# A change to a kernel

A Trainium2 kernel in Tile for eight cores. Each change is traced through the code before it is run; then its result is given, and at the end why.

## The inputs

From the reference program:

~~~python
D_MODEL = 1024
BATCH = 1
SEQ = 512
DEPTH = 2
GRID_W = 64
CTX_LEN = 256
N_MIXERS = 2
FF_HIDDEN = 2816
RW_HEAD = 64
RW_HEADS = D_MODEL // RW_HEAD
DECAY_LORA = 64
AAA_LORA = 64
GATE_LORA = 160
HY_N_FILT = 2
HY_BANDS = 16
HY_EMB = 2 * HY_BANDS + 1
HY_HID = 64
HY_FAST_DECAY = 0.3
HY_SLOW_DECAY = 1.5
HY_TARGET = 1e-2
NORM_EPS = 1e-6
GN_EPS = 64e-5
N_RWKV = (DEPTH + N_MIXERS - 1) // N_MIXERS
N_HYENA = DEPTH // N_MIXERS
kernel_name = 'hybrid_rwkv7_hyena_diffusion_block'
F32 = jnp.float32
_first_inputs = setup_float32
~~~

The reference program's inputs, by name, type and shape, before any split over the cores:

~~~text
x: bfloat16 [1, 512, 1024]
c: bfloat16 [1, 1024]
ctx: bfloat16 [1, 256, 1024]
c_ctx: bfloat16 [1024]
mod_w: bfloat16 [2, 1024, 9216]
mod_b: bfloat16 [2, 9216]
norm_g: bfloat16 [2, 3, 1024]
ffn_w_gu: bfloat16 [2, 2, 1024, 5632]
ffn_w_down: bfloat16 [2, 2, 2816, 1024]
rw_mix: bfloat16 [1, 6, 1024]
rw_w_rkv: bfloat16 [1, 3, 1024, 1024]
rw_w_o: bfloat16 [1, 1024, 1024]
rw_w0: bfloat16 [1, 2, 1024]
rw_w1: bfloat16 [1, 2, 1024, 64]
rw_w2: bfloat16 [1, 2, 64, 1024]
rw_a0: bfloat16 [1, 2, 1024]
rw_a1: bfloat16 [1, 2, 1024, 64]
rw_a2: bfloat16 [1, 2, 64, 1024]
rw_g1: bfloat16 [1, 1024, 160]
rw_g2: bfloat16 [1, 160, 1024]
rw_k_k: bfloat16 [1, 1024]
rw_k_a: bfloat16 [1, 1024]
rw_r_k: bfloat16 [1, 16, 64]
rw_ln_g: bfloat16 [1, 1024]
rw_ln_b: bfloat16 [1, 1024]
hy_w_in: bfloat16 [1, 1024, 3072]
hy_conv_w: bfloat16 [1, 3, 3072]
hy_conv_b: bfloat16 [1, 3072]
hy_f_w1: bfloat16 [1, 33, 64]
hy_f_b1: bfloat16 [1, 64]
hy_f_freq: bfloat16 [1, 2, 64]
hy_f_w2: bfloat16 [1, 64, 64]
hy_f_b2: bfloat16 [1, 64]
hy_f_w3: bfloat16 [1, 64, 2048]
hy_deltas: bfloat16 [1, 2, 1024]
hy_bias: bfloat16 [1, 2, 1024]
hy_w_out: bfloat16 [1, 1024, 1024]
final_g: bfloat16 [1024]
~~~

## The kernel

This version passes the check below. Parts that the changes do not touch are left out, as marked.

~~~python
import math
from contextlib import ExitStack
import ml_dtypes
import numpy as np
import concourse.bass as bass
from concourse import mybir
BF = mybir.dt.bfloat16
F16 = mybir.dt.float16
F32 = mybir.dt.float32
ALU = mybir.AluOpType
ACT = mybir.ActivationFunctionType
AX = mybir.AxisListType
# ... lines 13 to 17 left out
LEVELS = (2, 4, 8, 16, 32)
def input_shard_spec():
    last3 = (None, None, A8)
    return {
        "x": last3,
        "ctx": last3,
        "ffn_w_down": (None, None, A8, None),
        "final_g": (A8,),
        "rw_w_rkv": (None, None, None, A8),
        "rw_w_o": last3,
# ... lines 28 to 31 left out
        "rw_g2": last3,
# ... lines 33 to 37 left out
        "hy_deltas": last3,
        "hy_bias": last3,
        "hy_w_out": last3,
    }
def _constants():
# ... lines 43 to 53 left out
    for n in range(2):
# ... lines 55 to 57 left out
        cols.append(("maskM%d" % n, np.concatenate([lt, le64, lt, le64, low], 1)))
# ... lines 59 to 61 left out
    cols.append(("m1", np.concatenate([m1, m1], 1)))
    cols.append(("eye2", np.concatenate([eye, eye], 1)))
    for n in range(2):
        for s in LEVELS:
            colset = [q for q in range(128) if ((q % 64) // s) % 2 == n]
            m = np.zeros((128, 64), np.float32)
            for j, q in enumerate(colset):
                m[:, j] = ((hd == q // 64) & (tok // (2 * s) == (q % 64) // (2 * s))
                           & ((tok // s) % 2 == 1 - n))
            cols.append(("maskT%d_%d" % (n, s), m))
    rst = np.ones((128, 512), np.float32)
    rst[:, ::64] = 0.0
    cols.append(("rst", rst))
    off, o = {}, 0
    for k, v in cols:
        off[k] = (o, v.shape[1])
        o += v.shape[1]
    cb = np.concatenate([np.asarray(v, np.float32) for _, v in cols], 1).astype(ml_dtypes.bfloat16)
# ... lines 80 to 92 left out
    return (cb, off, cf, np.ascontiguousarray(fwd).astype(np.float16),
            np.ascontiguousarray(inv).astype(np.float16), eye.astype(np.float16))
def kernel(tc, ins, outs):
# ... lines 96 to 99 left out
    d_cb = nc.inline_tensor(cb_np, name="c_bf")
    d_cf = nc.inline_tensor(cf_np, name="c_f32")
    d_fwd = nc.inline_tensor(fwd_np, name="c_fwd")
    d_inv = nc.inline_tensor(inv_np, name="c_inv")
# ... lines 104 to 113 left out
    wk = wctx.enter_context(tc.sbuf_pool(name="wk", bufs=1))
    wk2 = wctx.enter_context(tc.sbuf_pool(name="wk2", bufs=2))
    def bank(name, shape=(128, 512), dt=F32):
        return ps.tile(list(shape), dt, name=name, tag="b")
    pid = nc.sync.partition_id()
# ... lines 119 to 121 left out
    cb = cons.tile([128, cb_np.shape[1]], BF, name="cb")
    cf = cons.tile([128, 132], F32, name="cf")
    eh = cons.tile([128, 128], F16, name="eh")
    def C(k):
        o, n = coff[k]
        return cb[:, o:o + n]
# ... lines 128 to 135 left out
    nc.scalar.dma_start(out=cb[:, 0:194], in_=d_cb[:, 0:194])
    nc.scalar.dma_start(out=pk[0:8, :], in_=ins["c"].rearrange("o (r c) -> (o r) c", c=128))
    nc.scalar.dma_start(out=pk[8:16, :], in_=ins["c_ctx"].rearrange("(r c) -> r c", c=128))
    own = bass.ds(pid * 128, 128)
    nc.sync.dma_start(out=pk[16:34, :],
                      in_=ins["mod_b"][:, :].rearrange("l (i q) -> (l i) q", q=1024)[:, own])
    nc.sync.dma_start(out=pk[34:40, :], in_=ins["norm_g"][:, :, :].rearrange("l i c -> (l i) c")[:, own])
    mw = {}
# ... lines 144 to 149 stand in the diff
            touch(mw[(l, i)][0:1, 0, 0:1], after)
            nc.sync.dma_start(
                out=mw[(l, i)][:],
                in_=ins["mod_w"][l, :, bass.ds(i * 1024 + pid * 128, 128)].rearrange("(k p) c -> p k c", p=128))
    load_mod(0, 0, 2)
    nc.scalar.dma_start(out=cf[:], in_=d_cf[:, 0:132])
    def load_vectors():
# ... lines 157 to 165 left out
        nc.sync.dma_start(out=pk2[50:59, :], in_=ins["hy_conv_w"][0].rearrange("j (i q) -> (j i) q", q=1024)[:, own])
        nc.sync.dma_start(out=pk2[59:62, :], in_=ins["hy_conv_b"][0].rearrange("(i q) -> i q", q=1024)[:, own])
        nc.sync.dma_start(out=pk2[112:118, :], in_=ins["rw_mix"][0][:, own])
    ffn_w = {}
    wts2 = None
    def load_ffn(l, i, part=None, after=None):
        if part in (None, 0):
            pool = wts2 if (l, i) == (1, 0) else wts
            gu = pool.tile([128, 8, 2, 352], BF, name="gu%d%d" % (l, i), tag="gu", bufs=1)
            dn = pool.tile([128, 3, 1024], BF, name="dn%d%d" % (l, i), tag="dn", bufs=1)
            ffn_w[(l, i)] = (gu, dn)
        gu, dn = ffn_w[(l, i)]
        for h in range(2):
            if part in (None, h):
                touch(gu[0:1, 0, h, 0:1], after)
                nc.sync.dma_start(
# ... lines 182 to 190 stand in the diff
    def ring(shape, dt, name):
        return comm.tile(shape, dt, name=name, tag="rx", bufs=5)
    def vcol(i):
        return vec[:, i:i + 1] if i < 40 else vec[:, 128 + i:129 + i]
    def allgather(out_ap, in_ap, pattern):
        with tc.collective(replica_groups=GROUPS, shared_outs=[out_ap], sems=1) as cc:
# ... lines 197 to 206 left out
    def rpow(dst, src_ap, n, mul, add, op1=ALU.add):
        tmp = small.tile([128, 16], F32, name="rp", tag="rp")
        if op1 == ALU.add:
            v.tensor_scalar(tmp[:, 0:n], src_ap, float(mul), float(add), ALU.mult, ALU.add)
        else:
            v.tensor_scalar(tmp[:, 0:n], src_ap, float(add), None, ALU.max)
        g.tensor_tensor(dst, tmp[:, 0:n], mh[:, 0:n], ALU.pow)
# ... lines 214 to 238 stand in the diff
        t_.transpose(xp[:, j * 128:(j + 1) * 128], xt[:, j, :], ident)
    v.tensor_copy(x[:], xp[:, 0:768])
    def stat(xcols, n, dst, nm, split=False):
        sq = small.tile([128, 512], BF, name="sq" + nm, tag="sq", bufs=2)
        s.activation(sq[:, 0:n], xcols, ACT.Square)
        pb = bank("ss" + nm)
        for j in range(n // 128):
            t_.matmul(pb[:, j:j + 1], sq[:, j * 128:(j + 1) * 128], C("ones")[:, 0:1], start=True, stop=True)
        if split:
            m = n // 128
            v.tensor_copy(dst[:, 0:m], pb[:, 0:m])
            v.tensor_tensor(dst[:, m:2 * m], pb[:, 0:m], dst[:, 0:m], ALU.subtract)
        else:
            v.tensor_copy(dst, pb[:, 0:n // 128])
# ... lines 253 to 285 left out
    def compute_mod(l, i0, i1):
        pb = bank("mod%d%d" % (l, i0))
        for i in range(i0, i1):
            for k in range(8):
                t_.matmul(pb[:, i * 4:i * 4 + 4], mw[(l, i)][:, k, :], sc[:, k, :], start=(k == 0), stop=(k == 7))
        hl = small.tile([128, 9, 2], F32, name="mhl%d%d" % (l, i0), tag="mhl")
        pv = pb[:, 0:36].rearrange("p (i w) -> p i w", w=4)
        v.tensor_tensor(hl[:, i0:i1, :], pv[:, i0:i1, 0:2],
                        vec[:, 16 + 9 * l + i0:16 + 9 * l + i1].unsqueeze(2).to_broadcast([128, i1 - i0, 2]), ALU.add)
        v.tensor_tensor(mod[l][:, i0:i1, :], hl[:, i0:i1, :], pv[:, i0:i1, 2:4], ALU.add)
# ... lines 296 to 299 left out
    def Acol(l, i, w):
        return Avec[:, l * 3 + i, w:w + 1]
    def mcol(l, i, w):
        return mod[l][:, i, w:w + 1]
    gate = cons.tile([128, 16], F32, name="gate")
    rs0 = gather_stat([(x[:, 512:768], 256), (x[:, 0:512], 512)], "s0")
    compute_mod(0, 0, 2)
    compute_A(0, 0)
    load_ffn(0, 0, 1, after=rs0[0:1, 0:1])
# ... lines 309 to 312 left out
    SEG = {"c": (512, 256, 1), "l0": (0, 256, 0), "l1": (256, 256, 0)}
    rsb_c = rs_bank(rs0, 0, 256, "c")
    rsb_l = rs_bank(rs0, 2, 512, "l")
    h0 = {}
    for seg in ("c", "l0", "l1"):
        o, n, w = SEG[seg]
        hs = comm.tile([128, 256], F16, name="h0s" + seg, tag="h0s", bufs=2)
        src = rsb_c if seg == "c" else rsb_l[:, o:o + 256]
        make_h(hs[:], x[:, o:o + n], src, n, Acol(0, 0, w), mcol(0, 0, w), seg)
        hr = ring([128, 8, 256], F16, "h0r" + seg)
# ... lines 323 to 336 stand in the diff
    def mod_d(i0, i1):
        compute_mod(1, i0, i1)
    def mod_e():
        for i in range(3):
            compute_A(1, i)
        v.tensor_scalar(gate[:, 6:8], mod[1][:, 2, :], 0.5, None, ALU.mult)
        v.tensor_scalar(gate[:, 8:10], mod[1][:, 5, :], 1.0, None, ALU.mult)
        v.tensor_scalar(gate[:, 10:12], mod[1][:, 8, :], 0.5, None, ALU.mult)
    MT = ((0, 128), (128, 128), (256, 96))
    def ffn_tail(hid, dn, n, dt, seg, nm, gcol):
        o = SEG[seg][0]
        snd = comm.tile([128, 8, 256], dt, name="as" + nm, tag="as", bufs=2)
        for d in range(8):
            pd = bank("pd" + nm)
            for m, (m0, mn) in enumerate(MT):
                t_.matmul(pd[:, 0:n], dn[0:mn, m, d * 128:(d + 1) * 128], hid[0:mn, m, 0:n],
# ... lines 353 to 357 left out
            if d % 3 == 2:
                yield
        rcv = ring([128, 8, 256], dt, "ar" + nm)
        alltoall(rcv[:], snd[:])
        yield
        pr = bank("pr" + nm)
        idt = eh[:] if dt == F16 else ident
# ... lines 365 to 370 stand in the diff
        gu, dn = ffn_w[(0, 0)]
        hr = h0[seg]
        hid = ffnp.tile([128, 3, 256], F16, name="hid0" + seg, tag="hid")
        for m, (m0, mn) in enumerate(MT):
            pg, pu = bank("pg" + seg), bank("pu" + seg)
            for k in range(8):
                t_.matmul(pg[0:mn, 0:n], gu[:, k, 0, m0:m0 + mn], hr[:, k, :], start=(k == 0), stop=(k == 7))
            for k in range(8):
                t_.matmul(pu[0:mn, 0:n], gu[:, k, 1, m0:m0 + mn], hr[:, k, :], start=(k == 0), stop=(k == 7))
            sg = ffnp.tile([128, 256], F32, name="sg0" + seg, tag="sg0")
            s.activation(sg[0:mn, :], pg[0:mn, 0:n], ACT.Silu)
            v.scalar_tensor_tensor(hid[0:mn, m, :], sg[0:mn, :], 1.0 / 16, pu[0:mn, 0:n], ALU.mult, ALU.mult)
            hids[(seg, m)] = hid[0:1, m, 0:1]
            yield
        w = SEG[seg][2]
        if seg == "c":
            mod_b()
        yield from ffn_tail(hid, dn, n, F16, seg, "0" + seg, gate[:, w:w + 1])
    wrkv = rwp.tile([128, 3, 8, 128], BF, name="wrkv")
    wl = rwp.tile([128, 8, 2, 2, 64], BF, name="wl")
    wg1 = rwp.tile([128, 8, 160], BF, name="wg1")
    w2p = rwp.tile([128, 2, 2, 128], BF, name="w2p")
    wg2 = rwp.tile([128, 2, 128], BF, name="wg2")
    wo = rwp.tile([128, 8, 128], BF, name="wo")
# ... lines 395 to 424 stand in the diff
        t_.transpose(vp2[:, 0:128], pk2[:], ident)
        v.tensor_copy(vec[:, 128:256], vp2[:, 0:128])
        w = vec[:, 128:256]
        v.tensor_scalar(dcol[:, 0:2], w[:, 41:43], 0.5, None, ALU.mult)
        v.tensor_scalar(dcol[:, 2:4], w[:, 43:45], 0.5, None, ALU.mult)
        v.tensor_scalar(dcol[:, 4:5], w[:, 46:47], 0.5, None, ALU.mult)
# ... lines 431 to 433 left out
    def shift_mix(seg_o, n, rsb, w, which, nm):
# ... lines 435 to 437 left out
        v.tensor_scalar(h[:, 0:n], t1[:, 0:n], Acol(0, 1, w), mcol(0, 3, w), ALU.mult, ALU.add)
        return h
    def shifted(h, n, lat, nm):
        sh = wk2.tile([128, 512], F32, name="sh" + nm, tag="sh", bufs=1)
        if lat:
# ... lines 443 to 458 left out
    def mix_gather(h, sh, n, which, nm):
        xs = comm.tile([128, 512], F16, name="xs" + nm + which, tag="xs", bufs=2)
        v.scalar_tensor_tensor(xs[:, 0:n], sh[:, 0:n], vcol(112 + MIX[which]), h[:, 0:n], ALU.mult, ALU.add)
        xr = comm.tile([128, 8, 512], F16, name="xr" + nm + which, tag="xr", bufs=2)
# ... lines 463 to 473 left out
    def time_mix(lat):
        n = 512 if lat else 256
        nt = n // 128
        nch = n // 64
        nm = "L" if lat else "C"
        o = 0 if lat else 512
        w = 0 if lat else 1
# ... lines 481 to 483 left out
        sh = shifted(h, n, lat, nm)
        R = {}
        ALIAS = {"la": "lw", "et": "hh", "et2": "sh", "ksq": "e1", "th": "tg", "hs0": "kf", "hs1": "nb"}
        T = lambda name, dt=F16: wk2.tile([128, 512], dt, name=name + nm, tag=ALIAS.get(name, name), bufs=1)
        xr = mix_gather(h, sh, n, "w", nm)
        pb = proj(lambda k: wl[:, k, 0, :, :].rearrange("p d r -> p (d r)"), xr, n, "w" + nm)
# ... lines 490 to 492 left out
        for d in range(2):
            pb = bank("w2" + nm)
            t_.matmul(pb[:, 0:n], w2p[:, 0, d, :], lw[:, 0:n], start=True, stop=True)
            th = T("th", F32)
            s.activation(th[:, 0:n], pb[:, 0:n], ACT.Tanh, bias=dcol[:, d:d + 1], scale=0.5)
            sv = T("s%d" % d, F32)
            v.tensor_scalar(sv[:, 0:n], th[:, 0:n], 1.0, None, ALU.add)
            cv = T("c%d" % d, F32)
            v.tensor_tensor_scan(cv[:, 0:n], C("rst")[:, 0:n], sv[:, 0:n], 0.0, ALU.mult, ALU.add)
            sS.append(sv)
            cum.append(cv)
        xr = mix_gather(h, sh, n, "k", nm)
        pb = proj(lambda k: wrkv[:, 1, k, :], xr, n, "k" + nm)
        kk_ = T("k")
        s.activation(kk_[:, 0:n], pb[:, 0:n], ACT.Copy)
        kkr = T("kkr", F32)
        v.tensor_scalar(kkr[:, 0:n], pb[:, 0:n], vcol(45), None, ALU.mult)
        ksq = T("ksq", BF)
        s.activation(ksq[:, 0:n], kkr[:, 0:n], ACT.Square)
        xr = mix_gather(h, sh, n, "a", nm)
        pb = proj(lambda k: wl[:, k, 1, :, :].rearrange("p d r -> p (d r)"), xr, n, "a" + nm)
        la = T("la")
        s.activation(la[:, 0:n], pb[:, 0:n], ACT.Copy)
        ta = []
        for d in range(2):
            pb = bank("a2" + nm)
            t_.matmul(pb[:, 0:n], w2p[:, 1, d, :], la[:, 0:n], start=True, stop=True)
            tv = T("ta%d" % d)
            s.activation(tv[:, 0:n], pb[:, 0:n], ACT.Tanh, bias=dcol[:, 2 + d:3 + d], scale=0.5)
            ta.append(tv)
# ... lines 523 to 527 left out
        v.tensor_copy(kss[:, 0:2 * nt], pb[:, 0:2 * nt])
        rpow(rk[:, 0:2 * nt], kss[:, 0:2 * nt], 2 * nt, 1.0, 1e-24, ALU.max)
        full = small.tile([128, 4, 128], F32, name="rkf" + nm, tag="rsf", bufs=2)
        v.tensor_copy(full[:, 0:nt, :].rearrange("p j (h q) -> p (j h) q", h=2),
                      rk[:, 0:2 * nt].unsqueeze(2).to_broadcast([128, 2 * nt, 64]))
        pb = bank("kb" + nm)
        bcast_rows(pb, [full[:, j, :] for j in range(nt)])
        kk = T("kk")
        v.tensor_tensor(kk[:, 0:n], kkr[:, 0:n], pb[:, 0:n], ALU.mult)
        xr = mix_gather(h, sh, n, "v", nm)
        pb = proj(lambda k: wrkv[:, 2, k, :], xr, n, "v" + nm)
        vv = T("v")
        s.activation(vv[:, 0:n], pb[:, 0:n], ACT.Copy)
        rr = gg = None
        if lat:
            xr = mix_gather(h, sh, n, "r", nm)
            pb = proj(lambda k: wrkv[:, 0, k, :], xr, n, "r" + nm)
            rr = T("r")
# ... lines 546 to 549 left out
            for q in range(2):
                qn = GQ[q]
                pb = bank("pjg" + nm)
                for k in range(8):
                    t_.matmul(pb[0:qn, 0:n], wg1[:, k, q * 128:q * 128 + qn], xr[:, k, 0:n], start=(k == 0), stop=(k == 7))
                tg = T("tg", F32)
                s.activation(tg[0:qn, 0:n], pb[0:qn, 0:n], ACT.Tanh, scale=0.5)
                hs = T("hs%d" % q)
                v.tensor_scalar(hs[0:qn, 0:n], tg[0:qn, 0:n], 0.5, 0.5, ALU.mult, ALU.add)
                sg.append(hs)
            pb = bank("g2" + nm)
            for q in range(2):
                t_.matmul(pb[:, 0:n], wg2[0:GQ[q], q, :], sg[q][0:GQ[q], 0:n], start=(q == 0), stop=(q == 1))
            gg = T("g")
            s.activation(gg[:, 0:n], pb[:, 0:n], ACT.Copy)
        kd, Pe = [], []
        u0 = 2 if lat else 0
        nu = nch // 4
        for d in range(2):
            f = T("kf")
            v.tensor_scalar(f[:, 0:n], ta[d][:, 0:n], dcol[:, 4:5], dcol[:, 5:6], ALU.mult, ALU.add)
            q = T("kd%d" % d)
            v.tensor_tensor(q[:, 0:n], f[:, 0:n], kk_[:, 0:n], ALU.mult)
            kd.append(q)
# ... lines 574 to 580 left out
            Pe.append(pe)
            e1, e2, e3 = T("e1", BF), T("e2", BF), T("e3", BF)
            tmp = T("et", F32)
            if d == 0:
# ... lines 585 to 587 left out
                if lat:
                    s.activation(e2[:, 0:n], cum[d][:, 0:n], ACT.Exp, scale=-KAP)
            else:
# ... lines 591 to 596 left out
                if lat:
                    s.activation(e2[:, 0:n], tm2[:, 0:n], ACT.Exp, scale=-KAP)
            for ui in range(nu):
                u = 1 + d if not lat else 2 * d + ui
                a0 = ui * 256
                for hh in range(2):
                    pp = slice(hh * 64, hh * 64 + 64)
                    V4 = lambda ap: ap[pp, a0:a0 + 256].rearrange("p (c q) -> p c q", q=64)
                    v.tensor_tensor(AR[u][pp, :, hh * 64:hh * 64 + 64], V4(kk), V4(e3), ALU.mult)
                    v.tensor_tensor(BK[u][pp, 0, :, hh * 64:hh * 64 + 64], V4(nb), V4(e1), ALU.mult)
                    v.tensor_tensor(BK[u][pp, 1, :, hh * 64:hh * 64 + 64], V4(kd[d]), V4(e1), ALU.mult)
                if lat:
                    F4 = lambda ap: ap[:, a0:a0 + 256].rearrange("p (c q) -> p c q", q=64)
                    v.tensor_tensor(AR[u][:, :, 128:192], F4(rr), F4(e2), ALU.mult)
        VT = []
        for ui in range(nu):
            vd = VD[ui + (1 if lat else 0)]
            for hh in range(2):
                pp = slice(hh * 64, hh * 64 + 64)
                g.tensor_copy(vd[pp, :, hh * 64:hh * 64 + 64],
                              vv[pp, ui * 256:ui * 256 + 256].rearrange("p (c q) -> p c q", q=64))
            vt = wk2.tile([128, 4, 192], BF, name="VT%d" % ui + nm, tag="VT", bufs=3)
            for hq in range(2):
                pb = bank("vt" + nm)
                for q in range(2):
                    c = hq * 2 + q
                    t_.matmul(pb[:, q * 192:q * 192 + 192], vd[:, c, :], eh_ii, start=True, stop=True)
                s.activation(vt[:, hq * 2:hq * 2 + 2, :], pb[:, 0:384].rearrange("p (a b) -> p a b", b=192), ACT.Copy)
            VT.append(vt)
        tm = dict(U={}, Pe=Pe, VT=VT, rr=rr, gg=gg, vv=vv, kd=kd, nu=nu, nch=nch)
        pairs = [[(0, 0), (1, 1)], [(0, 1), (1, 0)]] if lat else [[(0, 0), (1, 0)]]
        fill = iter(())
        for pi, pair in enumerate(pairs):
            todo = [(q, wkv_unit(2 * q[0] + q[1] if lat else 1 + q[0], q[0], VT[q[1]], lat, q[1], nm)) for q in pair]
            while todo:
                nxt = []
                for q, gen in todo:
                    try:
                        next(gen)
                        nxt.append((q, gen))
                    except StopIteration as e:
# ... lines 638 to 643 stand in the diff
            yield
        return tm
    def scan(tm, steps, nch, nm):
        for i in steps:
            for d in range(2):
                ch = i if d == 0 else nch - 1 - i
# ... lines 650 to 652 left out
            yield
    def run(gen, others=(), ratio=1):
        while True:
            try:
                next(gen)
            except StopIteration as e:
                return e.value
            for o in others:
                for _ in range(ratio):
                    next(o, None)
    eh_ii = None
    ehii = cons.tile([128, 192], F16, name="ehii")
# ... lines 665 to 668 left out
    def wkv_unit(u, d, vt, lat, ui, nm0):
        nm = nm0 + "%d%d" % (d, ui)
        ar, bk = AR[u], BK[u]
        Mt = ring([128, 4, 512], BF, "Mt" + nm)
        mk = C("maskM%d" % d)
        wA = 192 if lat else 128
        for c in range(4):
# ... lines 676 to 679 left out
            if lat:
# ... lines 681 to 688 left out
        yield
# ... lines 690 to 692 left out
            for c in range(4):
                t_.matmul(pb[:, c * 128:(c + 1) * 128], bk[:, q, c, :], ident, start=True, stop=True)
            s.activation(BT[:, q, :, :], pb[:].rearrange("p (c q) -> p c q", q=128), ACT.Copy)
        W0 = wk2.tile([128, 4, 128], BF, name="W0" + nm, tag="W0", bufs=2)
        pb = bank("w0" + nm)
        for c in range(4):
# ... lines 699 to 704 stand in the diff
        for q, Msrc in ((0, MabT), (1, Mab)):
            v.tensor_tensor(XZ[:, :, q, :], Msrc, m1[:, 0:1, :].to_broadcast([128, 4, 128]), ALU.mult)
        v.tensor_tensor(XZ[:].rearrange("p c z q -> p c (z q)"), XZ[:].rearrange("p c z q -> p c (z q)"),
                        C("eye2").unsqueeze(1).to_broadcast([128, 4, 256]), ALU.add)
        yield
        sl = 0
        slot_ctr[d] += 1
        for i, lv in enumerate(LEVELS):
            last = i == len(LEVELS) - 1
            Tm = TT[(d, sl, i)]
            cs = lambda ap, two: ap.rearrange("p (b two s) -> p b two s", two=2, s=lv)[:, :, two, :]
            pb = bank("T" + nm)
            for c in range(4):
                t_.matmul(pb[:, c * 64:c * 64 + 64].rearrange("p (b s) -> p b s", s=lv), MabT[:, c, :],
                          cs(XZ[:, c, 1, :], d), start=True, stop=True)
            v.tensor_tensor(
                Tm[:].rearrange("p c (b two s) -> p c b two s", two=2, s=lv)[:, :, :, d, :],
                pb[:, 0:256].rearrange("p (c b s) -> p c b s", c=4, s=lv),
                C("maskT%d_%d" % (d, lv)).rearrange("p (b s) -> p b s", s=lv).unsqueeze(1).to_broadcast([128, 4, 64 // lv, lv]),
                ALU.mult)
            pz = bank("Z" + nm)
            for c in range(4):
                if not last:
                    oX = pz[:, 256 + c * 64:256 + c * 64 + 64].rearrange("p (b s) -> p b s", s=lv)
                    t_.matmul(oX, XZ[:, c, 0, :], cs(Tm[:, c, :], d), start=True, stop=True)
                oZ = pz[:, c * 64:c * 64 + 64].rearrange("p (b s) -> p b s", s=lv)
                t_.matmul(oZ, Tm[:, c, :], cs(XZ[:, c, 0, :], 1 - d), start=True, stop=True)
            XZc = XZ[:].rearrange("p c z (b two s) -> p c z b two s", two=2, s=lv)
            dz = XZc[:, :, 0, :, 1 - d, :]
# ... lines 734 to 739 stand in the diff
        for c in range(4):
            t_.matmul(pb[:, c * 128:(c + 1) * 128], XZ[:, c, 0, :], W0[:, c, :], start=True, stop=True)
        pv = pb[:].rearrange("p (c w q) -> p c w q", w=2, q=64)
        wb = WB[u]
        v.tensor_copy(wb[0:64, :, :, 0, :], pv[0:64])
        s.activation(wb[64:128, :, :, 1, :], pv[64:128], ACT.Copy)
        yield
# ... lines 747 to 754 left out
        if lat:
# ... lines 756 to 761 left out
        if lat:
            if not Y:
                Y["b"] = bank("Y")
                Y["first"] = True
            for c in range(4):
                oY = Y["b"][:, (ui * 4 + c) * 64:(ui * 4 + c) * 64 + 64]
                t_.matmul(oY, wbv(c, 1), MrbT[:, c, :], start=Y["first"], stop=False)
                Y["first"] = False
                t_.matmul(oY, vt[:, c, 0:128], MrkT[:, c, :], start=False, stop=False)
        return dict(G=G, Rh=Rh, BT=BT, Mt=Mt, wbv=wbv)
    def state_step(tm, d, ch, nm):
# ... lines 773 to 776 left out
        first = True
        if ST[d] is not None:
            t_.matmul(pb[:, 0:128], un["G"][:, c, :], ST[d][:], start=True, stop=False)
            first = False
        t_.matmul(pb[:, 0:128], un["BT"][:, 0, c, :], un["wbv"](c, 1), start=first, stop=False)
        t_.matmul(pb[:, 0:128], un["BT"][:, 1, c, :], vt[:, c, 0:128], start=False, stop=True)
        S = wk2.tile([128, 128], BF, name="S%d" % d + nm, tag="S%d" % d, bufs=9)
        if d == 0:
            s.activation(S[:], pb[:, 0:128], ACT.Copy, scale=tm["Pe"][d][:, ch:ch + 1])
        else:
            v.tensor_scalar(S[:], pb[:, 0:128], tm["Pe"][d][:, ch:ch + 1], None, ALU.mult)
        ST[d] = S
# ... lines 789 to 815 stand in the diff
        ui, c = ch // 4, ch % 4
        for d in range(2):
            un = tml["U"][(d, ui)]
            t_.matmul(oY, S_at[d][ch][:], un["Rh"][:, c, :], start=False, stop=(d == 1 and ch == 7))
    def post_wkv():
        n = 512
# ... lines 822 to 848 left out
        rb = T("rb", F16)
# ... lines 850 to 858 left out
        z = T("z", F16)
        v.scalar_tensor_tensor(z[:], y2[:], dcol[:, 8:9], tml["gg"][:], ALU.add, ALU.mult)
        zr = comm.tile([128, 8, 512], F16, name="zr", tag="xr", bufs=2)
        for hq in range(2):
            cs = slice(hq * 256, hq * 256 + 256)
            allgather(zr[:, :, cs], z[:, cs], "R p f -> S p R f")
            po = bank("po")
            for k in range(8):
                t_.matmul(po[:, 0:256], wo[:, k, :], zr[:, k, cs], start=(k == 0), stop=(k == 7))
            v.scalar_tensor_tensor(x[:, cs], po[:, 0:256], gate[:, 2:3], x[:, cs], ALU.mult, ALU.add)
    bones_h = cons.tile([128, 128], F16, name="bonesh")
    v.tensor_copy(bones_h[:], C("bones"))
    post_wkv()
    wctx.close()
    fctx = ExitStack()
    ffnp = fctx.enter_context(tc.sbuf_pool(name="ffnp1", bufs=2))
    wts2 = fctx.enter_context(tc.sbuf_pool(name="wts2", bufs=1))
# ... lines 876 to 882 stand in the diff
    v.tensor_copy(shs[:, 1:2], mcol(1, 0, 0))
    v.tensor_copy(shs[:, 2:3], mcol(1, 3, 0))
    v.tensor_copy(shs[:, 3:4], mcol(1, 6, 0))
    allgather(shr[:], shs[:], "R p f -> S p R f")
    def send_u(seg, A, nm):
        o = SEG[seg][0]
        snd = comm.tile([128, 260], BF, name="us" + nm, tag="us", bufs=2)
        rcv = ring([128, 8, 260], BF, "ur" + nm)
        v.tensor_scalar(snd[:, 0:256], x[:, o:o + 256], A, None, ALU.mult)
        stat(x[:, o:o + 256], 256, snd[:, 256:260], "u" + nm, True)
        allgather(rcv[:], snd[:], "R p f -> S p R f")
        red = small.tile([128, 8], F32, name="red" + nm, tag="red")
        v.tensor_reduce(red[:, 0:2], rcv[:, :, 256:260].rearrange("p r (h n) -> p n r h", h=2), AX.XY, ALU.add)
        rs = small.tile([128, 8], F32, name="rs" + nm, tag="rs")
        rpow(rs[:, 0:2], red[:, 0:2], 2, 1.0 / 1024, EPS)
        pb = rs_bank(rs, 0, 256, nm)
        rsb = ffnp.tile([128, 256], F32, name="rsb" + nm, tag="rsb", bufs=3)
        s.activation(rsb[:], pb[:, 0:256], ACT.Copy)
        return rcv, rsb
    def ffn_bias(l, i, j):
        gu, dn = ffn_w[(l, i)]
        pb = bank("fb")
        for h in range(2):
            for m, (m0, mn) in enumerate(MT):
# ... lines 907 to 915 left out
    def ffn(l, i, seg, ur, bt, gcol, nm):
        gu, dn = ffn_w[(l, i)]
        rcv, rsb = ur
        n = 256
        hid = ffnp.tile([128, 3, 256], BF, name="hid" + nm, tag="hid")
        for m, (m0, mn) in enumerate(MT):
            pg, pu = bank("pg" + nm), bank("pu" + nm)
            for h, pp in ((0, pg), (1, pu)):
                for k in range(8):
                    t_.matmul(pp[0:mn, 0:n], gu[:, k, h, m0:m0 + mn], rcv[:, k, 0:256], start=(k == 0), stop=(k == 7))
            tg = ffnp.tile([128, 256], F32, name="tg" + nm, tag="tgf")
            v.tensor_tensor(tg[0:mn, :], pg[0:mn, 0:n], rsb[0:mn, :], ALU.mult)
            sg = ffnp.tile([128, 256], BF, name="sg" + nm, tag="sgf")
            s.activation(sg[0:mn, :], tg[0:mn, :], ACT.Silu, bias=bt[0:mn, m:m + 1])
# ... lines 930 to 968 stand in the diff
        v.tensor_copy(wf[:, 64:128], fw[0:64, 64:128])
        fc = hyp.tile([64, 8], F32, name="fc")
# ... lines 971 to 978 stand in the diff
        for ly in range(2):
            pb = bank("fm")
            t_.matmul(pb[0:64, :], wmat, src, start=True, stop=True)
            arg = hy2.tile([64, 512], F32, name="farg", tag="P0", bufs=1)
            v.tensor_scalar(arg[:], pb[0:64, :], fc[:, 2 + ly:3 + ly], fc[:, 4 + ly:5 + ly], ALU.mult, ALU.add)
            kq = hy2.tile([64, 512], F32, name="fkq", tag="P1", bufs=1)
# ... lines 985 to 988 left out
            hid = hy2.tile([64, 512], F32 if ly == 0 else F16, name="fhid%d" % ly, tag="P%d" % (2 + ly), bufs=1)
            s.activation(hid[:], arg[:], ACT.Sin)
            src = hid[:]
            wmat = wf[0:64, 64:128]
        ad = hyp.tile([128, 256], F32, name="fad")
        s.activation(ad[:], db[:], ACT.Abs)
        filt = hyp.tile([128, 4, 256], F16, name="filt")
        for j in range(4):
            pb = bank("f3")
            t_.matmul(pb[:, 0:256], hid[0:64, j * 128:(j + 1) * 128], fw[0:64, 128:384], start=True, stop=True)
# ... lines 999 to 1001 left out
        v.tensor_tensor(filt[0:1, 0, :], filt[0:1, 0, :], bi[:], ALU.add)
        H = hyp.tile([128, 8, 256], F16, name="Hs")
        for f in range(8):
            pb = bank("fH")
            for j in range(4):
                t_.matmul(pb[:, 0:256], Fw[:, j, f * 128:(f + 1) * 128], filt[:, j, :], start=(j == 0), stop=(j == 3))
# ... lines 1008 to 1010 left out
    bhy = bank("bhy")
    for i in range(3):
        for k in range(8):
            t_.matmul(bhy[:, i:i + 1], win[:, i, k, :], shr[:, k, 2:3], start=(k == 0), stop=(k == 7))
    bh = hyp.tile([128, 4], F32, name="bh")
    v.tensor_copy(bh[:, 0:3], bhy[:, 0:3])
# ... lines 1017 to 1022 stand in the diff
        v.memset(pp_[:, i, 0:2], 0.0)
        v.memset(pp_[:, i, 514:516], 0.0)
    for hq, q in enumerate(LS):
        rcv, rsb = ur3[q]
        for i in (2, 0, 1):
            pb = bank("hi")
            for k in range(8):
                t_.matmul(pb[:, 0:256], win[:, i, k, :], rcv[:, k, 0:256], start=(k == 0), stop=(k == 7))
            tmp = hy2.tile([128, 256], F32, name="hit", tag="hit")
            v.tensor_tensor(tmp[:], pb[:, 0:256], rsb[:], ALU.mult)
            s.activation(pp_[:, i, 2 + hq * 256:2 + hq * 256 + 256], tmp[:], ACT.Identity, bias=bh[:, i:i + 1])
    cu = hyp.tile([128, 3, 512], F16, name="cu")
# ... lines 1035 to 1041 left out
    cdt = F16
    zz = None
    for f in range(2):
        pt = bank("ct", (128, 1024), cdt)
        idt = eh[:] if cdt == F16 else ident
# ... lines 1047 to 1051 left out
        for fi in range(8):
            dst = (pr if fi < 4 else pi)[:, (fi % 4) * 128:(fi % 4) * 128 + 128]
            for j in range(4):
                t_.matmul(dst, Fw[:, j, fi * 128:(fi + 1) * 128], ct[:, j, :], start=(j == 0), stop=(j == 3))
# ... lines 1056 to 1058 left out
        P = [hy2.tile([128, 512], F32, name="P%d" % a, tag="P%d" % a, bufs=1) for a in range(4)]
# ... lines 1060 to 1066 left out
        py = bank("cy")
        for fi in range(8):
            t_.matmul(py[:], Zc[:, fi, :], Fi[:, fi, :], start=(fi == 0), stop=(fi == 7))
# ... lines 1070 to 1076 left out
    for hq, q in enumerate(LS):
        cs = slice(hq * 256, hq * 256 + 256)
        allgather(zr[:, :, cs], zz[:, cs], "R p f -> S p R f")
        po = bank("po1")
        for k in range(8):
            t_.matmul(po[:, 0:256], wout[:, k, :], zr[:, k, cs], start=(k == 0), stop=(k == 7))
        v.scalar_tensor_tensor(x[:, cs], po[:, 0:256], gate[:, 8:9], x[:, cs], ALU.mult, ALU.add)
        ur4[q] = send_u(q, Acol(1, 2, 0), "11" + q)
    fin = hctx.enter_context(tc.sbuf_pool(name="fin", bufs=2))
    for hq, q in enumerate(LS):
        ffn(1, 1, q, ur4[q], b11, gate[:, 10:11], "11" + q)
# ... lines 1088 to 1110 left out
~~~

## The check

Each version is built for the chip and then run in the instruction-level simulator with its race detector on. The run must end, and the outputs must be finite and agree with the reference within bounds. A version can fail by a data race, a semaphore race, a deadlock, NaN or inf, wrong values, a read of memory that it has not written, or a refusal by the build. The simulator fills memory that was never written with NaN and refuses most reads of bytes that still belong to an earlier tile. Tile gives a tile its slot at its first write; tiles of one tag take their slots in the order in which the code first writes them, while other ready work may be reordered; a deadlock over slots is found when the kernel is built.

## Change 1, to the kernel above

~~~diff
--- before.py
+++ after.py
@@ -144,6 +144,12 @@
     def touch(dst, src):
         if src is not None:
             v.tensor_copy(dst, src)
+    def first(ap):
+        n = len(ap.shape)
+        return ap[(slice(0, 1),) + (0,) * (n - 2) + (slice(0, 1),)]
+    def ld(dst, src, after=None):
+        touch(first(dst), after)
+        nc.sync.dma_start(out=dst, in_=src)
     def load_mod(l, i0, i1, after=None):
         for i in range(i0, i1):
             mw[(l, i)] = modp.tile([128, 8, 128], BF, name="mw%d%d" % (l, i), tag="mw")
@@ -182,9 +188,8 @@
                     out=gu[:, :, h, :],
                     in_=ins["ffn_w_gu"][l, i, :, bass.ds(h * 2816 + pid * 352, 352)].rearrange("(k p) c -> p k c", p=128))
         if part in (None, 2):
-            touch(dn[0:1, 0, 0:1], after)
-            nc.sync.dma_start(out=dn[:, 0:2, :], in_=ins["ffn_w_down"][l, i, 0:256, :].rearrange("(k p) c -> p k c", p=128))
-            nc.sync.dma_start(out=dn[0:96, 2, :], in_=ins["ffn_w_down"][l, i, 256:352, :])
+            ld(dn[:, 0:2, :], ins["ffn_w_down"][l, i, 0:256, :].rearrange("(k p) c -> p k c", p=128), after)
+            ld(dn[0:96, 2, :], ins["ffn_w_down"][l, i, 256:352, :], after)
     load_ffn(0, 0, 0)
     nc.sync.dma_start(out=eh[:], in_=d_eh[:])
     ident = C("ident")
@@ -214,25 +219,6 @@
     def bcast_rows(dst_bank, cols):
         for j, cap in enumerate(cols):
             t_.matmul(dst_bank[:, j * 128:(j + 1) * 128], cap, cf[:, 0:128], start=True, stop=True)
-    AR, BK, VD = [], [], []
-    for u in range(4):
-        AR.append(wk.tile([128, 4, 192], BF, name="AR%d" % u))
-        BK.append(wk.tile([128, 2, 4, 128], BF, name="BK%d" % u))
-        v.memset(AR[u][:], 0.0)
-        v.memset(BK[u][:], 0.0)
-    for u in range(3):
-        VD.append(wk.tile([128, 4, 128], F16, name="VD%d" % u))
-        v.memset(VD[u][:], 0.0)
-    TT = {}
-    for n in range(2):
-        for sl in range(1):
-            for i, lv in enumerate(LEVELS):
-                TT[(n, sl, i)] = wk.tile([128, 4, 128], BF, name="TT%d%d%d" % (n, sl, i))
-                v.memset(TT[(n, sl, i)][:], 0.0)
-    WB = []
-    for u in range(4):
-        WB.append(wk.tile([128, 4, 2, 2, 64], BF, name="WB%d" % u))
-        v.memset(WB[u][:], 0.0)
     x = cons.tile([128, 768], F32, name="xres")
     xp = bank("xp", (128, 1024), BF)
     for j in range(6):
@@ -323,14 +309,15 @@
         allgather(hr[:], hs[:], "R p f -> S p R f")
         h0[seg] = hr
     load_ffn(0, 0, 2, after=h0["c"][0:1, 0, 0:1])
-    load_mod(0, 2, 5)
+    load_mod(0, 2, 3, h0["l0"][0:1, 0, 0:1])
+    load_mod(0, 3, 5, h0["l1"][0:1, 0, 0:1])
     load_vectors()
     def mod_b():
         compute_mod(0, 2, 5)
         compute_A(0, 1)
         v.tensor_scalar(gate[:, 0:2], mod[0][:, 2, :], 8.0, None, ALU.mult)
     def mod_c():
-        compute_mod(0, 5, 9)
+        compute_mod(0, 7, 9)
         compute_A(0, 2)
         v.tensor_scalar(gate[:, 2:4], mod[0][:, 5, :], 16.0, None, ALU.mult)
         v.tensor_scalar(gate[:, 4:6], mod[0][:, 8, :], 0.5, None, ALU.mult)
@@ -365,6 +352,25 @@
         for r in range(8):
             t_.matmul(pr[:, 0:n], idt, rcv[:, r, :], start=(r == 0), stop=(r == 7))
         v.scalar_tensor_tensor(x[:, o:o + n], pr[:, 0:n], gcol, x[:, o:o + n], ALU.mult, ALU.add)
+    AR, BK, VD = [], [], []
+    for u in range(4):
+        AR.append(wk.tile([128, 4, 192], BF, name="AR%d" % u))
+        BK.append(wk.tile([128, 2, 4, 128], BF, name="BK%d" % u))
+        v.memset(AR[u][:], 0.0)
+        v.memset(BK[u][:], 0.0)
+    for u in range(3):
+        VD.append(wk.tile([128, 4, 128], F16, name="VD%d" % u))
+        v.memset(VD[u][:], 0.0)
+    TT = {}
+    for n in range(2):
+        for sl in range(1):
+            for i, lv in enumerate(LEVELS):
+                TT[(n, sl, i)] = wk.tile([128, 4, 128], BF, name="TT%d%d%d" % (n, sl, i))
+                v.memset(TT[(n, sl, i)][:], 0.0)
+    WB = []
+    for u in range(4):
+        WB.append(wk.tile([128, 4, 2, 2, 64], BF, name="WB%d" % u))
+        v.memset(WB[u][:], 0.0)
     hids = {}
     def ffn0(seg):
         n = 256
@@ -395,30 +401,32 @@
     v.memset(w2p[:], 0.0)
     qsel = cons.tile([128, 4], F32, name="qsel")
     d_q = nc.inline_tensor(np.repeat(np.eye(4, dtype=np.float32), 2, axis=0).reshape(8, 1, 4).repeat(128, 1), name="c_q")
+    kp = lambda ap: ap.rearrange("(k p) c -> p k c", p=128)
     def load_rw(step, after=None):
         if step == 0:
-            touch(wl[0:1, 0, 0, 0, 0:1], after)
             for n in range(2):
-                nc.sync.dma_start(out=wl[:, :, 0, n, :], in_=ins["rw_w1"][0, n].rearrange("(k p) c -> p k c", p=128))
+                ld(wl[:, :, 0, n, :], kp(ins["rw_w1"][0, n]), after)
+                touch(w2p[n * 64:n * 64 + 1, 0, n, 0:1], after)
                 nc.sync.dma_start(out=w2p[n * 64:(n + 1) * 64, 0, n, :], in_=ins["rw_w2"][0, n])
                 nc.sync.dma_start(out=w2p[n * 64:(n + 1) * 64, 1, n, :], in_=ins["rw_a2"][0, n])
             nc.sync.dma_start(out=qsel[:], in_=d_q[bass.ds(pid, 1), :, :].rearrange("o p f -> (o p) f"))
-            nc.sync.dma_start(out=wrkv[:, 1, :, :], in_=ins["rw_w_rkv"][0, 1].rearrange("(k p) c -> p k c", p=128))
         elif step == 1:
-            touch(wl[0:1, 0, 1, 0, 0:1], after)
+            ld(wrkv[:, 1, :, :], kp(ins["rw_w_rkv"][0, 1]), after)
+        elif step == 2:
             for n in range(2):
-                nc.sync.dma_start(out=wl[:, :, 1, n, :], in_=ins["rw_a1"][0, n].rearrange("(k p) c -> p k c", p=128))
-            nc.sync.dma_start(out=wrkv[:, 2, :, :], in_=ins["rw_w_rkv"][0, 2].rearrange("(k p) c -> p k c", p=128))
-            nc.sync.dma_start(out=cb[:, 194:], in_=d_cb[:, 194:])
-        elif step == 2:
-            touch(wrkv[0:1, 0, 0, 0:1], after)
-            nc.sync.dma_start(out=wrkv[:, 0, :, :], in_=ins["rw_w_rkv"][0, 0].rearrange("(k p) c -> p k c", p=128))
-            nc.sync.dma_start(out=wg1[:], in_=ins["rw_g1"][0].rearrange("(k p) c -> p k c", p=128))
-            nc.sync.dma_start(out=wg2[:, 0, :], in_=ins["rw_g2"][0, 0:128, :])
-            nc.sync.dma_start(out=wg2[0:32, 1, :], in_=ins["rw_g2"][0, 128:160, :])
+                ld(wl[:, :, 1, n, :], kp(ins["rw_a1"][0, n]), after)
         elif step == 3:
-            touch(wo[0:1, 0, 0:1], after)
-            nc.sync.dma_start(out=wo[:], in_=ins["rw_w_o"][0].rearrange("(k p) c -> p k c", p=128))
+            ld(wrkv[:, 2, :, :], kp(ins["rw_w_rkv"][0, 2]), after)
+        elif step == 4:
+            ld(cb[:, 194:], d_cb[:, 194:], after)
+        elif step == 5:
+            ld(wrkv[:, 0, :, :], kp(ins["rw_w_rkv"][0, 0]), after)
+        elif step == 6:
+            ld(wg1[:], kp(ins["rw_g1"][0]), after)
+            ld(wg2[:, 0, :], ins["rw_g2"][0, 0:128, :], after)
+            ld(wg2[0:32, 1, :], ins["rw_g2"][0, 128:160, :], after)
+        elif step == 7:
+            ld(wo[:], kp(ins["rw_w_o"][0]), after)
     dcol = cons.tile([128, 16], F32, name="dcol")
     def vectors():
         vp2 = bank("vp2", (128, 1024), BF)
@@ -638,6 +646,8 @@
                         tm["U"][q] = e.value
                 todo = nxt
                 next(fill, None)
+                if lat:
+                    next(late, None)
                 yield
             fill = scan(tm, range(4 * pi, 4 * pi + 4), nch, nm)
         for _ in fill:
@@ -699,6 +709,7 @@
             t_.matmul(pb[:, c * 128:c * 128 + 64], ar[:, c, 0:128], C("ii"), start=True, stop=True)
             t_.matmul(pb[:, c * 128 + 64:c * 128 + 128], MakT[:, c, :], vt[:, c, 128:192], start=True, stop=True)
         s.activation(W0[:], pb[:].rearrange("p (c q) -> p c q", q=128), ACT.Copy)
+        mark[0] = W0[0:1, 0, 0:1]
         yield
         XZ = wk2.tile([128, 4, 2, 128], BF, name="XZ" + nm, tag="XZ", bufs=2)
         m1 = C("m1").rearrange("p (a b) -> p a b", b=128)
@@ -734,6 +745,7 @@
             v.tensor_tensor(dz, pz[:, 0:256].rearrange("p (c b s) -> p c b s", c=4, s=lv), dz, ALU.add)
             if not last:
                 dx = XZc[:, :, 1, :, d, :]
+                mark[0] = XZ[0:1, 0, 1, 0:1]
                 v.tensor_tensor(dx, pz[:, 256:512].rearrange("p (c b s) -> p c b s", c=4, s=lv), dx, ALU.add)
             yield
         pb = bank("W" + nm)
@@ -789,27 +801,54 @@
     run(ffn0("c"))
     load_rw(0, hids[("c", 0)])
     load_rw(1, hids[("c", 1)])
+    load_rw(2, hids[("c", 2)])
     def latents0():
-        yield from ffn0("l0")
-        load_mod(0, 5, 9, hids[("l0", 0)])
-        load_rw(2, hids[("l0", 1)])
+        it = ffn0("l0")
+        next(it)
+        load_rw(3, hids[("l0", 0)])
+        next(it)
+        load_rw(4, hids[("l0", 1)])
+        next(it)
+        load_mod(0, 5, 7, hids[("l0", 2)])
+        yield from it
+        it = ffn0("l1")
+        next(it)
+        compute_mod(0, 5, 7)
+        load_mod(0, 7, 9, hids[("l1", 0)])
+        yield
+        next(it)
+        load_rw(5, hids[("l1", 1)])
+        yield
+        next(it)
         mod_c()
-        yield from ffn0("l1")
+        load_rw(6, hids[("l1", 2)])
+        yield
+        yield from it
     vectors()
     lat0 = latents0()
     box = {}
     def ctx_chain():
         box["c"] = yield from time_mix(False)
+    def later_loads():
+        for i in range(9):
+            load_mod(1, i, i + 1, mark[0])
+            yield
+            if i % 3 == 2:
+                compute_mod(1, i - 2, i + 1)
+        mod_e()
+        load_rw(7, mark[0])
+        yield
+        for part in range(3):
+            load_ffn(0, 1, part, mark[0])
+            yield
+    mark = [None]
     run(ctx_chain(), [lat0])
     for _ in lat0:
         pass
-    for i0 in (0, 3, 6):
-        load_mod(1, i0, i0 + 3, hids[("l1", 0)])
-        mod_d(i0, i0 + 3)
-    mod_e()
-    load_rw(3)
-    load_ffn(0, 1)
+    late = later_loads()
     tml = run(time_mix(True))
+    for _ in late:
+        pass
     yb = Y["b"]
     for ch in range(8):
         oY = yb[:, ch * 64:ch * 64 + 64]
@@ -876,7 +915,6 @@
     hctx = ExitStack()
     hyp = hctx.enter_context(tc.sbuf_pool(name="hyp", bufs=1))
     hy2 = hctx.enter_context(tc.sbuf_pool(name="hy2", bufs=2))
-    load_ffn(1, 0)
     shs = comm.tile([128, 4], BF, name="shs")
     shr = comm.tile([128, 8, 4], BF, name="shr")
     v.tensor_copy(shs[:, 0:1], mcol(0, 6, 0))
@@ -930,39 +968,47 @@
             tu = ffnp.tile([128, 256], BF, name="tu" + nm, tag="tuf")
             v.tensor_tensor(tu[0:mn, :], pu[0:mn, 0:n], rsb[0:mn, :], ALU.mult)
             v.scalar_tensor_tensor(hid[0:mn, m, :], tu[0:mn, :], bt[0:mn, 3 + m:4 + m], sg[0:mn, :], ALU.add, ALU.mult)
+            hids[(nm, m)] = hid[0:1, m, 0:1]
         run(ffn_tail(hid, dn, n, BF, seg, nm, gcol))
     b01 = ffn_bias(0, 1, 0)
     LS = ("l0", "l1")
     ur = {q: send_u(q, Acol(0, 2, 0), "01" + q) for q in LS}
     ur2 = {}
+    win = hyp.tile([128, 3, 8, 128], BF, name="win")
+    wout = hyp.tile([128, 8, 128], BF, name="wout")
+    Fw = hyp.tile([128, 4, 1024], F16, name="Fw")
+    Fi = hyp.tile([128, 8, 512], F16, name="Fi")
+    fw = hyp.tile([128, 512], BF, name="fw")
+    fv = hyp.tile([64, 4], BF, name="fv")
+    db = hyp.tile([128, 256], BF, name="db")
+    bi = hyp.tile([1, 256], BF, name="bi")
+    zt = hyp.tile([33, 512], F32, name="zt")
+    hq_ = [("01l0", 0), ("01l0", 1), ("01l0", 2), ("01l1", 0), ("01l1", 1), ("01l1", 2)]
+    for hq, q in enumerate(LS):
+        if hq == 0:
+            g0 = ur["l1"][0][0:1, 0, 0:1]
+            for part in range(3):
+                load_ffn(1, 0, part, g0)
+            ld(fw[0:33, 0:64], ins["hy_f_w1"][0], g0)
+            ld(fw[0:64, 64:128], ins["hy_f_w2"][0], g0)
+            touch(fw[0:1, 128:129], g0)
+            nc.sync.dma_start(out=fw[0:64, 128:384].rearrange("p (i c) -> p i c", i=2),
+                              in_=ins["hy_f_w3"][0].rearrange("p (i q) -> p i q", q=1024)[:, :, own])
+            ld(fv[:, 0:1], ins["hy_f_b1"].rearrange("o c -> c o"), g0)
+            ld(fv[:, 1:2], ins["hy_f_b2"].rearrange("o c -> c o"), g0)
+            ld(fv[:, 2:4], ins["hy_f_freq"][0].rearrange("o c -> c o"), g0)
+            ld(db[:], ins["hy_deltas"].rearrange("o i c -> (o i c)").partition_broadcast(128), g0)
+            ld(bi[:], ins["hy_bias"].rearrange("o i c -> o (i c)"), g0)
+            ld(zt[:], d_cf[0:33, 132:644], g0)
+        ffn(0, 1, q, ur[q], b01, gate[:, 4:5], "01" + q)
+        if hq == 0:
+            for a_ in range(2):
+                ld(Fw[:, 2 * a_:2 * a_ + 2, :], d_fwd[:, 2 * a_:2 * a_ + 2, :], hids[("01l0", a_ + 1)])
+        else:
+            for i in range(3):
+                ld(win[:, i, :, :], kp(ins["hy_w_in"][0, :, bass.ds(i * 1024 + pid * 128, 128)]), hids[("01l1", i)])
+        ur2[q] = send_u(q, Acol(1, 0, 0), "10" + q)
     b10 = ffn_bias(1, 0, 1)
-    for q in LS:
-        ffn(0, 1, q, ur[q], b01, gate[:, 4:5], "01" + q)
-        ur2[q] = send_u(q, Acol(1, 0, 0), "10" + q)
-    load_ffn(1, 1)
-    win = hyp.tile([128, 3, 8, 128], BF, name="win")
-    for i in range(3):
-        nc.sync.dma_start(out=win[:, i, :, :],
-                          in_=ins["hy_w_in"][0, :, bass.ds(i * 1024 + pid * 128, 128)].rearrange("(k p) c -> p k c", p=128))
-    wout = hyp.tile([128, 8, 128], BF, name="wout")
-    nc.sync.dma_start(out=wout[:], in_=ins["hy_w_out"][0].rearrange("(k p) c -> p k c", p=128))
-    Fw = hyp.tile([128, 4, 1024], F16, name="Fw")
-    nc.sync.dma_start(out=Fw[:], in_=d_fwd[:])
-    Fi = hyp.tile([128, 8, 512], F16, name="Fi")
-    nc.sync.dma_start(out=Fi[:], in_=d_inv[:])
-    fw = hyp.tile([128, 512], BF, name="fw")
-    nc.sync.dma_start(out=fw[0:33, 0:64], in_=ins["hy_f_w1"][0])
-    nc.sync.dma_start(out=fw[0:64, 64:128], in_=ins["hy_f_w2"][0])
-    nc.sync.dma_start(out=fw[0:64, 128:384].rearrange("p (i c) -> p i c", i=2),
-                      in_=ins["hy_f_w3"][0].rearrange("p (i q) -> p i q", q=1024)[:, :, bass.ds(pid * 128, 128)])
-    fv = hyp.tile([64, 4], BF, name="fv")
-    nc.sync.dma_start(out=fv[:, 0:1], in_=ins["hy_f_b1"].rearrange("o c -> c o"))
-    nc.sync.dma_start(out=fv[:, 1:2], in_=ins["hy_f_b2"].rearrange("o c -> c o"))
-    nc.sync.dma_start(out=fv[:, 2:4], in_=ins["hy_f_freq"][0].rearrange("o c -> c o"))
-    db = hyp.tile([128, 256], BF, name="db")
-    nc.sync.dma_start(out=db[:], in_=ins["hy_deltas"].rearrange("o i c -> (o i c)").partition_broadcast(128))
-    bi = hyp.tile([1, 256], BF, name="bi")
-    nc.sync.dma_start(out=bi[:], in_=ins["hy_bias"].rearrange("o i c -> o (i c)"))
     def filters():
         wf = hyp.tile([64, 128], F32, name="wf")
         v.tensor_copy(wf[0:33, 0:64], fw[0:33, 0:64])
@@ -971,8 +1017,6 @@
         v.tensor_copy(fc[:, 0:4], fv[:])
         v.tensor_tensor(fc[:, 4:6], fc[:, 0:2], fc[:, 2:4], ALU.mult)
         MAGIC = 12582912.0
-        zt = hyp.tile([33, 512], F32, name="zt")
-        nc.sync.dma_start(out=zt[:], in_=d_cf[0:33, 132:644])
         src = zt[:]
         wmat = wf[0:33, 0:64]
         hid = None
@@ -1017,6 +1061,14 @@
     ur3 = {}
     for q in LS:
         ffn(1, 0, q, ur2[q], b10, gate[:, 6:7], "10" + q)
+        for a_ in range(2):
+            if q == "l0":
+                ld(Fi[:, 4 * a_:4 * a_ + 4, :], d_inv[:, 4 * a_:4 * a_ + 4, :], hids[("10l0", a_)])
+        if q == "l0":
+            ld(wout[:], kp(ins["hy_w_out"][0]), hids[("10l0", 2)])
+        else:
+            for part in range(3):
+                load_ffn(1, 1, part, hids[("10l1", part)])
         ur3[q] = send_u(q, Acol(1, 1, 0), "h" + q)
     pp_ = hyp.tile([128, 3, 516], F16, name="hp")
     for i in range(3):
~~~

### Trace

1. Hunks in order.
- `first`/`ld`: a one-element `touch`, then a sync DMA.
- `load_ffn` part 2: both `dn` loads go through `ld`.
- Memsets of AR, BK, VD, TT, WB (pool `wk`) move below `ffn_tail`.
- `load_mod(0, 2, 5)` is split and tied to `h0["l0"]` and `h0["l1"]`; `mod_c` computes only 7 to 9.
- `load_rw`: four steps become eight; `cb[:, 194:]` becomes step 4, and `wrkv[:, 2]` becomes step 3.
- `time_mix` calls `next(late, None)` when `lat`; `wkv_unit` sets `mark[0]` to W0 or XZ.
- `latents0` is rewritten; `later_loads` takes the layer-1 mod loads, `mod_e`, step 7 and `load_ffn(0, 1)`.
- Hyena weights, `load_ffn(1, 0)` and `load_ffn(1, 1)` move into the FFN loops; `b10` moves after the first of them; `zt` moves out of `filters`.

2. `first`: for `wl[:, :, 0, n, :]` the shape is [128, 8, 64], so n = 3 and the index is `[0:1, 0, 0:1]`. For `fv[:, 0:1]`, n = 2 gives `[0:1, 0:1]`. For `dn[0:96, 2, :]` it is again 2-D. Every target is an SBUF element, copied by VectorE with one input, so there is no quadrant question between two inputs. `touch(w2p[64:65, 0, 1, 0:1])` starts at partition 64 with a source at partition 0; it is a single-input copy. The DMA then covers each touched element: `w2p[64:128, 0, 1, :]` includes it, and `fw[0:64, 128:384]` includes `fw[0:1, 128:129]`. The VectorE write and the DMA overlap in bytes, so Tile draws the dependency.

3. Moved memsets. Who reads AR, BK, VD, TT or WB first? `time_mix` writes half-blocks into AR and BK, and `wkv_unit` reads them; both run only after `run(ffn0("c"))`. The memsets stand before `hids = {}`, which precedes that. Zeros are present before use; closed.

4. Mod slots. Do the loads ever need more live tiles than before? Tiles (0,2), (0,3), (0,4) are three, consumed by `mod_b` inside `ffn0("c")`. Then `load_mod(0, 5, 7)` gives two, `compute_mod(0, 5, 7)` consumes them, `load_mod(0, 7, 9)` gives two more, and `mod_c` consumes those. The old form loaded four at 5 to 9. In `later_loads`, i = 0, 1, 2 load three, then `compute_mod(1, 0, 3)`; i = 3..5 and 6..8 repeat. The old form also held three. No greater demand. `mod[0][:, 5, :]`, needed for `gate[:, 2:4]`, is written by the earlier `compute_mod(0, 5, 7)`.

5. Generator order in `latents0`. `ffn0` yields after each m, having set `hids[(seg, m)]` first. `next(it)` at l0 therefore makes `hids[("l0", 0)]` exist before `load_rw(3, ...)`, and likewise for 1 and 2. There is no `yield` between these three, so the first `next(lat0)` emits steps 3 and 4 and the load of mod 5, 6 together. For l1, the gaps carry a `yield`. The hid reads stay ahead of slot reuse, since a release depends on every accessor.

6. Does the context chain read anything before its load is emitted? Steps 0, 1 and 2 (w, k, a) are emitted before `run(ctx_chain(), [lat0])`. Steps 3 (v) and 4 (`cb[:, 194:]`) come in the first trip of `lat0`, which `run` takes only after the chain's first yield. `C("rst")` is read in the decay loop, and its columns lie in the late part: `m1` and `eye2` alone are 384 columns before it. The printed part of `time_mix` shows no yield before that loop. The body between `w = 0 if lat else 1` and `sh = shifted(...)`, where the statistic is gathered, and the body after the first `proj`, are left out. A yield there would put the load first; its absence would leave `rst` unwritten at the scan. The deciding lines are left out, so this stays open and is not counted as a finding. What is printed does bear on it: the three l0 chunks are chained without yields, while the l1 chunks are not, so v and the constants arrive as one block at whatever the first yield is.

7. `mark`. It is assigned `[None]` before `run(ctx_chain(), ...)` starts any `wkv_unit`. Could `later_loads` touch from a tile whose slot has gone to a newer one? First latent round: `mark[0]` is the last context XZ, and both new units stop at the yield before W0. Second round: each unit allocates W0 (two slots) and `mark[0]` is the second W0. Third round: XZ tiles are allocated, but `mark[0]` is still that W0. Level rounds: `mark[0]` is the newest XZ. Start of pair two: the old XZ again, with no new XZ until its third round, when `mark[0]` has moved to the new W0. No reader follows a reallocation in program order; closed. `next(late, None)` runs only when `lat`, and `late` is bound before `time_mix(True)`.

8. Drain. Nine mod loads, `mod_e`, step 7 and three FFN parts make 13 yields; `for _ in late: pass` finishes whatever remains before `post_wkv` reads `wo` and before `wctx.close()` releases the pool that `mark` points into. Every `gate` column from 6 to 11 is written before layer 1 uses it.

9. `load_ffn(0, 1)` takes the `gu` and `dn` slots (bufs=1) after all `ffn0` readers of (0, 0) were emitted and `lat0` was drained. No wait points forward.

10. Layer-0 FFN loop. `load_ffn(1, 0)` runs at hq = 0 with `wts2` already made, and `b10` follows the loop. `g0` is the gathered tile of l1, still read later by `ffn`. `hids[("01l0", 1)]` and `("01l0", 2)` are set by `ffn` with nm `"01l0"`; `("01l1", i)` likewise. `Fw` halves cover 0:2 and 2:4; `win` covers i = 0, 1, 2. `fw`, `fv`, `db`, `bi` and `zt` are written before `filters` reads them.

11. Layer-1 loop. `Fi` blocks 0:4 and 4:8 load after l0; `wout` too, before the `po1` matmuls. `load_ffn(1, 1)` parts 0, 1, 2 follow the last ffn(1, 0), and its slots belong to (0, 1), whose readers are all earlier. The line that makes `b11` is left out; the printed `ffn(1, 1, ...)` comes after.

12. Banks. `compute_mod` inside `later_loads` takes a bank and releases it after the add into `mod[l]`; `Y["b"]` is long-lived already. The matmuls there wait on DMAs gated by an earlier W0 or XZ, so no cycle appears.

13. Weighing. No certain fault follows from the printed lines. The riskiest new access is `C("rst")` in the context scan against `ld(cb[:, 194:], ...)` at step 4; if it failed, it would be a read of unwritten memory, met first. The uninterrupted l0 block answers it provided the chain yields before the scan, which lies in left-out lines. The forecast is a pass, with that read as the main doubt.

Verdict before the run: it passes the check (chance of passing: 60 in 100).

### Result

The version read memory that it had not written, or went out of bounds.

~~~text
concourse.bass_interp.WorkerFailure: Worker process crashed during simulation: 1 (exit code 1), 2 (exit code 1), 3 (exit code 1), 4 (exit code 1), 5 (exit code 1), 6 (exit code 1), 7 (exit code 1), 8 (exit code 1)
Worker 1 raised RuntimeError: Attempt to read data for sbuf tensor cb_129 (id: 7) accessed memory that's uninitialized
(The other workers' errors are in this exception's `raised`, and on stderr.)
~~~

## Trying a fix

Step 6 named this read but left it open: `cb_129`, read uninitialized, is `cb`, whose columns from 194 now load at step 4 in `lat0`. The chain likely has no yield before its `rst` scan, and `wrkv[:, 2]` shares that delay. `lat0`'s first block must precede the chain and `vectors()`.

~~~diff
--- before.py
+++ after.py
@@ -825,6 +825,7 @@
         yield
         yield from it
+    lat0 = latents0()
+    next(lat0)
     vectors()
-    lat0 = latents0()
     box = {}
     def ctx_chain():
~~~

`next(lat0)` emits all three l0 chunks, `load_rw(3)`, `load_rw(4)` and the loads of mod 5 and 6 before any line of the context chain, with their `hids` ties kept. It stops at the yield after d = 2 in `ffn_tail`, before a new `rx` tile is taken, so slot demand barely moves. The drain still finishes `lat0`. The remaining risk is a second fault in the later loads, such as a left-out reader of `gu11` placed before its load. Chance of passing: 77 in 100.

The patched version passed the check.

The run confirms that emitting the first block of `lat0` before the chain cures the unwritten read; the patched version was not run on a chip. That no yield comes before the scan rested on left-out lines. "must precede the chain and `vectors()`" goes too far: the printed lines of `vectors` read no late column. Given up is this block's interleaving with the chain; by the printed code, `load_rw` steps 3 and 4 emitted before the chain and tied to `hids[("c", 2)]` should also do (not run).

## Why change 1 failed

The deciding rule is the generator order in the code, joined to the checker's ban on unwritten reads: `run` calls `next(gen)` on the chain before `next(o, None)` on `lat0`, and a DMA emitted after its reader can only be held behind that read. Before the change, `load_rw(1, hids[("c", 1)])` carried the constants ahead of `run(ctx_chain(), [lat0])`. The message names `cb` but not the columns; that the scan is the first read is taken from the printed lines. On a chip the scan would use whatever bytes SBUF held (not run).

The trace in hindsight. Step 6 reached the right pair and then let go: "The deciding lines are left out, so this stays open and is not counted as a finding." Step 13 forecast a pass on the proviso that "the chain yields before the scan", a yield no printed line shows. The printed code leans the other way: `shifted`, `mix_gather` and `proj` are plain calls, not `yield from`, and the first printed yield of `time_mix` stands in the pair loop, after the scan, the v projection and `mk = C("maskM%d" % d)` in `wkv_unit`.

Step 6 saw that v and the constants come as one block, but did not follow `wrkv[:, 2, k, :]` as a second possible unwritten read. The patched version emits both loads before the chain. Step 6 gave `m1` and `eye2` as 384 columns, which the printed lines support only as a lower bound, since the width of `m1` is not printed. Its conclusion that `rst` lies in the late part stands either way.

To carry over. When a load moves into a generator that is interleaved with its consumer, follow the two in the order in which they emit: each load must be emitted before the consumer's first read of its bytes. For reads before the consumer's first yield, no load in the interleaved generator comes early enough unless that generator is advanced first; where lines are left out, a yield that is not printed must not be counted on.
